# A change to a kernel

A Trainium2 kernel in raw Bass. Each change is traced through the code before it is run; then its result is given, and at the end why.

## The inputs

From the reference program:

~~~python
D_MODEL = 1024
BATCH = 1
SEQ = 512
DEPTH = 1
ROPE_THETA = 500000.0
NORM_EPS = 1e-6
BLOCK_Q = 128
MLA_HEADS = 8
MLA_NOPE_DIM = 64
MLA_ROPE_DIM = 32
MLA_QK_DIM = MLA_NOPE_DIM + MLA_ROPE_DIM
MLA_V_DIM = 64
MLA_Q_RANK = 384
MLA_KV_RANK = 256
MLA_WIDTH = MLA_HEADS * MLA_V_DIM
DIFF_HEADS = 4
DIFF_HEAD_DIM = 64
DIFF_V_DIM = 2 * DIFF_HEAD_DIM
DIFF_ROT_DIM = DIFF_HEAD_DIM // 4
DIFF_QK_WIDTH = DIFF_HEADS * 2 * DIFF_HEAD_DIM
DIFF_WIDTH = DIFF_HEADS * DIFF_V_DIM
N_BRANCHES = 2
IN_SIZES = (MLA_Q_RANK, MLA_KV_RANK, MLA_ROPE_DIM, DIFF_QK_WIDTH, DIFF_QK_WIDTH, DIFF_WIDTH, N_BRANCHES * D_MODEL)
IN_WIDTH = MLA_Q_RANK + MLA_KV_RANK + MLA_ROPE_DIM + 2 * DIFF_QK_WIDTH + DIFF_WIDTH + N_BRANCHES * D_MODEL
FFN_HIDDEN = ((-(-8 * D_MODEL // 3) + 255) // 256) * 256
CHUNK = 64
EPS = 1e-6
ATT_HEADS = 16
ATT_KV_HEADS = 2
HEAD_DIM = 64
ATT_GROUP = ATT_HEADS // ATT_KV_HEADS
ATT_WIDTH = ATT_HEADS * HEAD_DIM
KV_WIDTH = ATT_KV_HEADS * HEAD_DIM
def setup_inputs(seed=0):
    out = dict(first_inputs(seed))
    for name, value in second_inputs(seed + 1).items():
        if name != "x":
            out[name + "_2"] = value
    return out
def setup_inputs(seed=0):
    import zlib
    import numpy as np
    out = dict(_drawn_inputs(seed))
    spreads = {}
    factors = {'norm_mix_g': 3.063,
     'b_gate': 3.195,
     'mla_q_norm_g': 8.0,
     'mla_kv_norm_g': 8.0,
     'diff_lambda_k1': 8.0,
     'diff_lambda_q2': 8.0,
     'diff_subln_g': 6.647,
     'norm_ffn_g': 3.972,
     'norm_final_g': 2.842,
     'norm_g_2': 3.021,
     'b_merge_2': 24.562,
     'att_sinks_2': 64.0,
     'sg_b_2': 2.905,
     'sg_ln_g_2': 8.0,
     'sg_ln_b_2': 29.666}
    for name, (base, spread) in spreads.items():
        noise = np.random.default_rng([zlib.crc32(name.encode()), seed]).standard_normal(out[name].shape)
        drawn = base * np.exp(spread * noise) if base else spread * noise
        out[name] = __import__('jax').numpy.asarray(drawn.astype(out[name].dtype))
    for name, factor in factors.items():
        out[name] = (out[name] * factor).astype(out[name].dtype)
    return out
~~~

## The kernel

This version passes the check below. Parts that the changes do not touch are left out, as marked.

~~~python
import math
from contextlib import ExitStack
import concourse.bass as bass
from concourse import mybir
ALU = mybir.AluOpType
ACT = mybir.ActivationFunctionType
AX = mybir.AxisListType
F32 = mybir.dt.float32
F32R = mybir.dt.float32r
I32 = mybir.dt.int32
P = 128
S = 512
TT = S // P
D = 1024
KD = D // P
# ... lines 16 to 18 left out
MH, MN, MR, MV = 8, 64, 32, 64
MQ = MN + MR
QR, KVR = 384, 256
LAT = QR + KVR + MR
DH, DD, DV = 4, 64, 128
# ... lines 24 to 26 left out
AH, AG, AD = 16, 2, 64
# ... lines 28 to 30 left out
ROW0 = {}
# ... lines 32 to 39 stand in the diff
_u = 0
for _n, _c in COUNTS:
    U0[_n] = _u
# ... lines 43 to 48 left out
for _n, _c in COUNTS:
    for _i in range(_c):
# ... lines 51 to 57 left out
        elif _at == _per - 1:
            for _b in range(4):
                FULL[_g + _b // 2, _b % 2] = ("first", _first + _b + 1) if _b < 3 else ("used", len(GROUP))
            _first, _g = _first + 3, _g + 2
def group_of(u):
# ... lines 63 to 93 stand in the diff
    return 2 * (g - sum(a < g for a in ACT_FREED)) + m + 1
# ... lines 95 to 101 left out
def build(nc, A):
    with ExitStack() as ctx:
        def sem(name):
            return ctx.enter_context(nc.semaphore(name))
        def sems(names):
            return [sem(n) for n in names.split()]
        def keep(name, shape, dt=F32):
            return ctx.enter_context(nc.sbuf_tensor(name, shape, dt))
        def overlay(*tensors):
            with ExitStack() as sub:
                return [sub.enter_context(nc.sbuf_tensor(n, s, d)) for n, s, d in tensors]
# ... lines 113 to 123 left out
        assert NROWS <= 64
# ... lines 125 to 156 stand in the diff
        with ExitStack() as b2:
            def b2keep(name, shape, dt=F32):
                return b2.enter_context(nc.sbuf_tensor(name, shape, dt))
            def b2share(*tensors):
                with ExitStack() as sub:
                    return [sub.enter_context(nc.sbuf_tensor(n, s, d)) for n, s, d in tensors]
# ... lines 163 to 177 left out
        ps_s = ctx.enter_context(nc.psum_tensor("ps_s", [P, 2, S], F32))
        ps_t = ctx.enter_context(nc.psum_tensor("ps_t", [P, S], F32))
# ... lines 180 to 200 left out
        first_bank_full, bank_free, bank_free_act = sems("first_bank_full bank_free bank_free_act")
# ... lines 202 to 208 left out
        dve_chain, act_chain, pool_chain = sems("dve_chain act_chain pool_chain")
        (norm_squared, rstd_made, norm_scaled, norm_scaled_act, norm_turned, norm_hi, norm_lo) = sems(
            "norm_squared rstd_made norm_scaled norm_scaled_act norm_turned norm_hi norm_lo")
        angle_ready, sincos_made, lam_summed, lam_exp = sems("angle_ready sincos_made lam_summed lam_exp")
# ... lines 213 to 218 stand in the diff
         diff_rinv_made) = sems(
            "diff_s_full diff_max_made diff_exp_made diff_p_ready diff_t_full diff_pt_made diff_pv_done "
            "diff_rinv_made")
        (o_copied, o_squared, diff_rstd_made, o_scaled, o_turned, od_hi_made, od_made) = sems(
            "o_copied o_squared diff_rstd_made o_scaled o_turned od_hi_made od_made")
        merged, merged_hi, merged_lo, h_hi_made, h_lo_made = sems("merged merged_hi merged_lo h_hi_made h_lo_made")
# ... lines 225 to 241 left out
        wbm, wbd, wout = chunks(A["w_branch_mla"]), chunks(A["w_branch_diff"]), chunks(A["w_out"])
# ... lines 243 to 246 left out
        def unit_source(u):
# ... lines 248 to 260 left out
            if name in ("out", "wo"):
# ... lines 262 to 268 stand in the diff
            if name == "qn":
# ... lines 270 to 274 left out
            if name == "mv":
                return ukv[:, :, :, MN:MN + MV], 2, 512
# ... lines 277 to 284 stand in the diff
                m = {"att": wao, "sgo": wso}[name]
                return m[:, :, c0:c0 + w], 8, w
# ... lines 287 to 291 left out
        def _(sp):
# ... lines 293 to 300 left out
            def straight(u):
                if u >= 2:
                    sp.wait_ge(w_lo_made, u - 1)
                load(u, u % 2, *unit_source(u))
# ... lines 305 to 356 left out
                sp.dma_start(ov[:, t, :], res[:, t, :]).then_inc(out_written, 16)
# ... lines 358 to 364 stand in the diff
            pool.memset(ident[:, :], 1.0).then_inc(pool_chain, 1)
            pool.memset(tmp[:, 0, 0:P], 0.0).then_inc(pool_chain, 1)
            pool.memset(tmp[:, 1, :], 0.0).then_inc(pool_chain, 1)
# ... lines 368 to 380 left out
            G = nc.gpsimd
            linked = [4]
            def linked_after(ins):
# ... lines 384 to 389 stand in the diff
                linked_after(G.tensor_scalar(v, diff_ssq, 1.0 / DV, EPS, ALU.mult, ALU.add))
                if hd:
                    pool.wait_ge(o_scaled, TT * hd)
# ... lines 393 to 404 left out
        def _(act):
            def hi(u):
                s = u % 2
                src, k, w = unit_source(u)
                act.wait_ge(w_landed[s], landed_count(u))
                if u >= 2:
                    act.wait_ge(w_used, u - 1)
                nc.scalar.activation(w_hi[:, s, 0:k * w], stage[:, s, 0:k * w], ACT.Copy).then_inc(w_hi_made, 1)
            def bank(u, b):
                g, m = group_of(u) + b // 2, b % 2
                by, count = FULL[g, m]
                if by == "first":
                    act.wait_ge(first_bank_full, count)
                else:
                    act.wait_ge(w_used, count)
                return ps_mm[:, 2 * (g % 2) + m, :]
            def hi_half(u, h):
                s = u % 2
                src, k, w = unit_source(u)
                act.wait_ge(w_landed[s], landed_count(u))
                if u >= 2:
                    act.wait_ge(w_used, u - 1)
                n = k * w // 2
                ins = nc.scalar.activation(w_hi[:, s, h * n:(h + 1) * n], stage[:, s, h * n:(h + 1) * n], ACT.Copy)
                if h:
                    ins.then_inc(w_hi_made, 1)
            def squares(src, out, acc, signal):
                nc.scalar.activation(out, src, ACT.Square, accum_out=acc).then_inc(signal, 1)
            def norm_hi_chunk(row, base, k):
                act.wait_ge(norm_turned, base + k + 1)
                nc.scalar.activation(act_hi[:, k, :], side_bank(k), ACT.Copy,
                                     scale=col[:, ROW0[row] + k:ROW0[row] + k + 1]).then_inc(norm_hi, 1)
            def norm_hi_chunks(row, base):
# ... lines 438 to 445 stand in the diff
                                         ).then_inc(signal, 1)
# ... lines 447 to 479 left out
            act.wait_ge(bank_free, freed(2, 1))
            for t in range(TT):
                squares(lat[:, t, 0:QR], tmp[:, 0, 0:QR], ssq[:, t:t + 1], lat_squared)
# ... lines 483 to 510 stand in the diff
                    dst, i, scale = (qm, v - U0["qn"], MQ ** -0.5) if v < U0["qp"] else (km, v - U0["kn"], 1.0)
                    for m in range(2):
                        nc.scalar.activation(dst[0:MN, 4 * i + 2 * m + 1, :], bank(v, m)[MN:P, :],
                                             ACT.Copy, scale=scale).then_inc(nope_kept, 1)
                if v == U0["kn"] + 1 or v == U0["mv"]:
# ... lines 516 to 523 stand in the diff
                    nc.scalar.activation(om_hi[rr, h // 2, :], ps_o[rr, :], ACT.Copy).then_inc(o_hi_made, 1)
                if LAG <= p < NP + LAG:
# ... lines 526 to 540 left out
                                         accum_out=rsum[:, p % 4:p % 4 + 1]).then_inc(exp_made, 1)
# ... lines 542 to 554 stand in the diff
                if 0 <= hd < DH and r == 0:
                    act.wait_ge(diff_pv_done, 4 * hd + 4)
                    act.wait_ge(diff_rinv_made, hd + 1)
                    if hd:
                        act.wait_ge(o_turned, hd)
                    for t in range(TT):
                        c = 4 * (hd % 2) + t
                        nc.scalar.activation(o_sb[:, t * P:(t + 1) * P], ps_o[:, t * P:(t + 1) * P], ACT.Copy,
# ... lines 563 to 569 stand in the diff
                    q = p - LAG
# ... lines 571 to 587 left out
                if 0 <= hd < DH and r == 0:
# ... lines 589 to 596 stand in the diff
                if c >= 0:
                    act.wait_ge(merged, c + 1)
                    nc.scalar.activation(act_hi[:, c, :], gates[:, c, :], ACT.Copy, scale=0.5).then_inc(merged_hi, 1)
# ... lines 600 to 663 left out
            def z_bank(u, m):
                if u > U0["zs"]:
                    act.wait_ge(bank_free, freed(u - 1, m))
                nc.scalar.activation(tmp[:, m, :], bank(u, m), ACT.Tanh, scale=0.5
                                     ).then_inc(z_tanh, 1)
# ... lines 669 to 679 left out
            for p in range(WIN_STEPS + 1):
# ... lines 681 to 702 left out
                                             ).then_inc(win_exp_made, 1)
# ... lines 704 to 711 stand in the diff
            for i in range(4):
                u = U0["u2"] + i
                hi(u + 1)
                for m in range(2):
                    c = 2 * i + m
                    act.wait_ge(bank_free, freed(u - 1, m))
# ... lines 718 to 773 left out
        def _(dve):
# ... lines 775 to 782 left out
            def lo(u):
                s = u % 2
                src, k, w = unit_source(u)
                dve.wait_ge(w_hi_made, u + 1)
                V.tensor_tensor(w_lo[:, s, 0:k * w], stage[:, s, 0:k * w], w_hi[:, s, 0:k * w].bitcast(F32),
                                ALU.subtract).then_inc(w_lo_made, 1)
            def lo_half(u, h):
                s = u % 2
                src, k, w = unit_source(u)
                dve.wait_ge(w_hi_made, u + 1)
                n = k * w // 2
                ins = V.tensor_tensor(w_lo[:, s, h * n:(h + 1) * n], stage[:, s, h * n:(h + 1) * n],
                                      w_hi[:, s, h * n:(h + 1) * n].bitcast(F32), ALU.subtract)
                if h:
                    ins.then_inc(w_lo_made, 1)
            def bank(u, b):
                g, m = group_of(u) + b // 2, b % 2
                by, count = FULL[g, m]
                if by == "first":
                    dve.wait_ge(first_bank_full, count)
                else:
                    dve.wait_ge(w_used, count)
                return ps_mm[:, 2 * (g % 2) + m, :]
            def rsqrt_of(n, made=None, c0=0):
# ... lines 807 to 809 left out
                for step in range(3):
                    after(link(V.tensor_tensor(t, y, y, ALU.mult)))
                    after(link(V.scalar_tensor_tensor(out=t, in0=t, scalar=-0.5, in1=v, op0=ALU.mult, op1=ALU.mult)))
                    ins = V.scalar_tensor_tensor(out=y, in0=t, scalar=1.5, in1=y, op0=ALU.add, op1=ALU.mult)
# ... lines 814 to 863 left out
            for k in range(KD):
                dve.wait_ge(norm_hi, k + 1)
                if k < 4:
                    cc = slice(512 * k, 512 * k + 512)
                    ins = V.tensor_tensor(w_lo[:, 0, cc], stage[:, 0, cc], w_hi[:, 0, cc].bitcast(F32), ALU.subtract)
# ... lines 869 to 923 left out
            for t in range(TT):
                V.tensor_scalar(lat[:, t, 0:QR], lat[:, t, 0:QR], rstd[:, t:t + 1], None, ALU.mult
# ... lines 926 to 932 stand in the diff
                V.scalar_tensor_tensor(out=lt_lo[:, i, :], in0=side_bank(i), scalar=col[:, row:row + 1],
                                       in1=lt_hi[:, i, :].bitcast(F32), op0=ALU.mult, op1=ALU.subtract
# ... lines 935 to 941 stand in the diff
            t = tmp[rr, 1, :]
            after(link(V.stream_shuffle(t, src, swap16)))
            after(link(V.tensor_tensor(t, t, rope_m[rr, 1, :], ALU.mult)))
            after(link(V.tensor_tensor(tmp[rr, 0, :], src, rope_m[rr, 0, :], ALU.mult)))
# ... lines 946 to 952 stand in the diff
                t = tmp[:, m, :]
                c0 = link(V.stream_shuffle(t, src, swap))
                V.scalar_tensor_tensor(out=dst, in0=src, scalar=scale, in1=tab[:, 0, :], op0=ALU.mult, op1=ALU.mult
                                       ).then_inc(bank_free, 1)
                after(c0)
                after(link(V.scalar_tensor_tensor(out=t, in0=t, scalar=scale, in1=tab[:, 1, :], op0=ALU.mult,
                                                  op1=ALU.mult)))
                dve.wait_ge(bank_free, freed(u, m))
                if signal is not None:
                    V.tensor_tensor(dst, dst, t, ALU.add).then_inc(signal, 1)
                    dve.wait_ge(signal, count)
                else:
                    after(link(V.tensor_tensor(dst, dst, t, ALU.add)))
            for u in range(U0["qn"], U0["mv"]):
                if u != U0["kn"]:
                    lo(u + 1)
                for m in range(2):
# ... lines 970 to 975 left out
                    if u < U0["qp"]:
                        i = u - U0["qn"]
                        dve.wait_ge(nope_kept, 2 * i + m + 1)
                        V.tensor_scalar(qm[0:MN, 4 * i + 2 * m, :], src[0:MN, :], MQ ** -0.5, None, ALU.mult
                                        ).then_inc(bank_free, 1)
                    else:
                        i = u - U0["kn"]
                        dve.wait_ge(nope_kept, 4 + 2 * i + m + 1)
# ... lines 984 to 989 stand in the diff
                    n = P * (p % 4 + 1)
                    b = p % 4
                    dve.wait_ge(s_full, p + 1)
# ... lines 993 to 1002 left out
                if 1 <= p <= NP:
# ... lines 1004 to 1008 left out
# ... lines 1009 to 1040 stand in the diff
                    for e in range(2):
# ... lines 1042 to 1061 left out
                if 0 <= hd < DH and r == 2:
                    dve.wait_ge(diff_rstd_made, hd + 1)
# ... lines 1064 to 1079 stand in the diff
                                           ).then_inc(merged_lo, 1)
# ... lines 1081 to 1159 left out
            def z_bank(u, m, c, n):
                dve.wait_ge(z_tanh, n + 1)
                V.scalar_tensor_tensor(out=gu[:, c, :], in0=tmp[:, m, :], scalar=1.0, in1=bank(u, m), op0=ALU.add,
                                       op1=ALU.mult).then_inc(bank_free, 1)
# ... lines 1164 to 1188 left out
            for p in range(WIN_STEPS + 2):
# ... lines 1190 to 1221 left out
                if p >= LAG + 1 and (p - LAG - 1) % 4 == 3 and p - LAG - 1 < NP:
                    g8 = (p - LAG - 1) // 4
                    dve.wait_ge(win_pv_done, 4 * g8 + 4)
# ... lines 1225 to 1232 stand in the diff
            for i in range(4):
                u = U0["u2"] + i
                lo(u + 1)
                for m in range(2):
# ... lines 1237 to 1319 left out
        def _(pe):
# ... lines 1321 to 1392 left out
            acts_x = (act_hi, act_lo)
            def straight(u, kind, acts, a=0, b=None, chunk_waits=None, w_by_chunk=False):
                src, k, w = unit_source(u)
                g = group_of(u)
# ... lines 1397 to 1408 stand in the diff
                             start=True, stop=True)
# ... lines 1410 to 1430 left out
            turn_chunks(x_sc, 1, 0)
# ... lines 1432 to 1439 stand in the diff
                    pe.wait_ge(lat_lo, i - 3)
                for t in range(TT):
                    if i < 5:
                        ins = T.transpose(side_bank(i)[:, t * P:(t + 1) * P], lat[:, t, i * P:(i + 1) * P], ident[:, :])
# ... lines 1444 to 1451 stand in the diff
            for i in range(3):
                straight(U0["qn"] + i, "F", lat_q)
# ... lines 1454 to 1459 left out
            for p in range(MLA_STEPS):
# ... lines 1461 to 1472 left out
                if q >= 0:
# ... lines 1474 to 1476 left out
                        pe.wait_ge(pt_made, q)
# ... lines 1478 to 1484 stand in the diff
                        pe.wait_ge(bank_free, freed(U0["mv"], 3))
# ... lines 1486 to 1488 left out
                    rr = slice((h % 2) * MV, (h % 2) * MV + MV)
                    for j in range(t + 1):
# ... lines 1491 to 1500 stand in the diff
            NP = 4 * DH
            for p in range(DIFF_STEPS):
                if p < NP:
                    h, t = p // 4, p % 4
                    n = P * (t + 1)
# ... lines 1506 to 1513 stand in the diff
                if 0 <= q < NP:
# ... lines 1515 to 1518 left out
                    if q >= 7 and (q - 7) % 4 == 0:
                        pe.wait_ge(od_made, (q - 7) // 4 + 1)
# ... lines 1521 to 1527 stand in the diff
                    if t == 0 and h:
# ... lines 1529 to 1533 left out
                if q >= 6 and (q - 6) % 4 == 0:
                    hd = (q - 6) // 4
                    pe.wait_ge(o_scaled, 4 * hd + 4)
                    pe.wait_ge(diff_pt_made, min(q + 1, NP))
                    for t in range(TT):
# ... lines 1539 to 1545 stand in the diff
            turn_chunks(n_sc, 2, KD)
            uf = U0["ffn"]
            gf = group_of(uf)
            for h in range(2):
                unit(uf + h, (uf + h) % 2, (gf + h) % 2, lambda m: bank_due(gf + h, m), "F", 8, 256, acts_x,
                     chunk_waits=(norm_lo, KD) if h == 0 else None)
# ... lines 1552 to 1585 left out
            for p in range(WIN_STEPS):
# ... lines 1587 to 1605 left out
                if 0 <= q < NP:
# ... lines 1607 to 1613 left out
                    for e in range(2):
                        for kb in range(0 if q // 8 else 1, 2):
# ... lines 1616 to 1622 stand in the diff
                    pe.wait_ge(win_pt_made, min(q + 1, NP))
# ... lines 1624 to 1697 left out
~~~

## The check

Each version is built for the chip and then run in the instruction-level simulator with its race detector on. The run must end, and the outputs must be finite and agree with the reference within bounds. A version can fail by a data race, a semaphore race, a deadlock, NaN or inf, wrong values, a read of memory that it has not written, or a refusal by the build. The simulator fills memory that was never written with NaN and refuses most reads of bytes that still belong to an earlier tile.

## Change 1, to the kernel above

~~~diff
--- before.py
+++ after.py
@@ -32,8 +32,8 @@
 for _n, _c in ROWS:
     ROW0[_n] = sum(c for _, c in ROWS[:len(ROW0)])
 NROWS = sum(c for _, c in ROWS)
-COUNTS = [("lat", 3), ("gate_a", 4), ("qn", 2), ("qp", 1), ("kn", 2), ("mv", 1), ("gate_b", 4), ("dq", 2), ("dk", 2),
-          ("dv", 2), ("mrg_m", 4), ("mrg_d", 4), ("out", 4), ("ffn", 22), ("down", 12),
+COUNTS = [("lat", 3), ("dv", 2), ("qn", 2), ("qp", 1), ("kn", 2), ("mv", 1), ("dk", 2), ("dq", 2),
+          ("gate_m", 8), ("gate_b", 4), ("mrg_d", 4), ("out", 4), ("ffn", 22), ("down", 12),
           ("q2", 4), ("kv2", 1), ("za", 4), ("zs", 4), ("u2", 4), ("vs", 4), ("ga", 4), ("att", 4), ("gs", 4),
           ("sgo", 4), ("wo", 4)]
 U0 = {}
@@ -63,31 +63,39 @@
     return GROUP[u]
 def window_head(i, e):
     return 4 * (i // 2) + i % 2 + 2 * e
-ACT_FREED = ([group_of(U0[n]) + i for n in ("gate_a", "gate_b") for i in range(4)]
+ACT_FREED = ([group_of(U0[n]) + i for n in ("dk", "dq") for i in range(2)]
+             + [group_of(U0["gate_m"]) + 2 * i for i in range(4)]
+             + [group_of(U0["gate_b"]) + i for i in range(4)]
              + [group_of(U0["ffn"]) + 2 * j for j in range(KF // 2)]
              + [group_of(U0[n]) + i for n in ("za", "ga", "gs") for i in range(4)])
 LAG = 3
 class Stream:
-    def __init__(self, name, units, per, weights):
-        self.name, self.per = name, per
-        self.cuts = [units * per * sum(weights[:p]) // sum(weights) for p in range(len(weights) + 1)]
+    def __init__(self, first, per, weights):
+        self.first, self.per = first, per
+        total, begins = sum(per), [sum(per[:i]) for i in range(len(per))]
+        self.cuts = [total * sum(weights[:p]) // sum(weights) for p in range(len(weights) + 1)]
         def step_of(n):
             return next(p for p in range(len(weights)) if self.cuts[p + 1] > n)
+        self.begins = begins
         self.banks = {}
         self.starts = {}
-        for i in range(units):
-            self.starts[step_of(i * per)] = U0[name] + i
+        for i, (n0, n) in enumerate(zip(begins, per)):
+            self.starts[step_of(n0)] = first + i
             for m in range(2):
-                self.banks.setdefault(step_of(i * per + (m + 1) * per // 2 - 1) + 1, []).append((i, m))
+                self.banks.setdefault(step_of(n0 + (m + 1) * n // 2 - 1) + 1, []).append((first + i, m))
     def started(self, p):
         return self.starts.get(p)
+    def pieces(self, p):
+        a, b = self.cuts[p], self.cuts[p + 1]
+        return [(self.first + i, max(a, n0) - n0, min(b, n0 + n) - n0)
+                for i, (n0, n) in enumerate(zip(self.begins, self.per)) if a < b and n0 < b and a < n0 + n]
 MLA_STEPS = 4 * MH + LAG
-MLA_STREAM = Stream("gate_b", 4, 48, [0, 0, 1] + [2] * (MLA_STEPS - 3))
+MLA_STREAM = Stream(U0["dk"], [48] * 4, [0, 0, 1] + [2] * (MLA_STEPS - 3))
 DIFF_STEPS = 4 * DH + LAG + 4
-DIFF_STREAM = Stream("mrg_m", 4, 24, [2] * 4 * DH + [3] * LAG + [4, 4, 4, 0])
+DIFF_STREAM = Stream(U0["gate_m"] + 1, [24, 48, 24, 48, 24, 48, 24], [2] * 4 * DH + [3] * LAG + [4, 4, 4, 0])
 WIN_PIECES = 32
 WIN_STEPS = WIN_PIECES + LAG + 2
-WIN_STREAM = Stream("zs", 4, 48, [1] * WIN_STEPS)
+WIN_STREAM = Stream(U0["zs"], [48] * 4, [1] * WIN_STEPS)
 def act_freed(g, m):
     return 2 * sum(a < g for a in ACT_FREED) + m + 1
 def dve_freed(g, m):
@@ -125,32 +133,24 @@
         small = keep("small", [P, 384])
         rope2 = keep("rope2", [P, 2, S])
         tmp = keep("tmp", [P, 2, S])
-        (rope_m, rope_d, pt) = overlay(("rope_m", [P, 2, S], F32), ("rope_d", [P, 2, S], F32), ("pt", [P, 2, S], F32))
+        (rope_m, rope_d, pt, dq) = overlay(("rope_m", [P, 2, S], F32), ("rope_d", [P, 2, S], F32), ("pt", [P, 2, S], F32),
+                                           ("dq", [P, 2, S], F32))
         (p2, o_sb, o_sq) = overlay(("p2", [P, 2, S], F32), ("o_sb", [P, S], F32), ("o_sq", [P, S], F32))
         res = keep("res", [P, TT, D])
         (x_in, x_sc, rows, lamv, pos_i, pos_i2, pos_f, rt) = overlay(
             ("x_in", [P, TT, D], F32), ("x_sc", [P, TT, D], F32), ("rows", [P, P], F32), ("lamv", [P, 4, DD], F32),
             ("pos_i", [P, S], I32), ("pos_i2", [P, S], I32), ("pos_f", [P, 2, S], F32), ("rt", [P, 4, S], F32))
-        with ExitStack() as b1:
-            def b1keep(name, shape, dt=F32):
-                return b1.enter_context(nc.sbuf_tensor(name, shape, dt))
-            gates = b1keep("gates", [P, 16, S])
-            with ExitStack() as sub:
-                lt_hi = sub.enter_context(nc.sbuf_tensor("lt_hi", [P, 5, S], F32R))
-                lt_lo = sub.enter_context(nc.sbuf_tensor("lt_lo", [P, 5, S], F32R))
-            om_hi = b1keep("om_hi", [P, 4, S], F32R)
-            om_lo = b1keep("om_lo", [P, 4, S], F32R)
-            prob = b1keep("prob", [P, 4, S])
-            with ExitStack() as sub:
-                qm, km, vm = [sub.enter_context(nc.sbuf_tensor(n, s, F32)) for n, s in (
-                    ("qm", [P, MH, S]), ("km", [P, MH, S]), ("vm", [P, TT, MH * MV]))]
-            with ExitStack() as sub:
-                sub.enter_context(nc.sbuf_tensor("pad_lat", [P, MH, S], F32))
-                lat = sub.enter_context(nc.sbuf_tensor("lat", [P, TT, LAT], F32))
-            with ExitStack() as sub:
-                dq, dk, dv = [sub.enter_context(nc.sbuf_tensor(n, [P, TT, S], F32)) for n in ("dq", "dk", "dv")]
-                od_hi = sub.enter_context(nc.sbuf_tensor("od_hi", [P, DH, S], F32R))
-                od_lo = sub.enter_context(nc.sbuf_tensor("od_lo", [P, DH, S], F32R))
+        (qm, km, vm, dk, dv, om_hi, om_lo, prob, qd) = overlay(
+            ("qm", [P, MH, S], F32), ("km", [P, MH, S], F32), ("vm", [P, TT, MH * MV], F32), ("dk", [P, DH, S], F32),
+            ("dv", [P, TT, S], F32), ("om_hi", [P, 4, S], F32R), ("om_lo", [P, 4, S], F32R), ("prob", [P, 4, S], F32),
+            ("qd", [P, 2 * DH, S], F32R))
+        (kd_hi, kd_lo, gates, _, od) = overlay(
+            ("kd_hi", [P, 2 * DH, S], F32R), ("kd_lo", [P, 2 * DH, S], F32R), ("gates", [P, 8, S], F32),
+            ("pad_od", [P, 16, S], F32), ("od", [P, DH, 2, S], F32R))
+        (gates_b,) = overlay(("gates_b", [P, 8, S], F32))
+        (_, lt_hi, lt_lo, _, lat) = overlay(
+            ("pad_lt", [P, 28, S], F32), ("lt_hi", [P, 5, S], F32R), ("lt_lo", [P, 5, S], F32R),
+            ("pad_lat", [P, 2, S], F32), ("lat", [P, TT, LAT], F32))
         (h_hi, h_lo, sl, gf_b) = overlay(("h_hi", [P, KF, S], F32R), ("h_lo", [P, KF, S], F32R),
                                          ("sl", [P, 2, S], F32), ("gf_b", [P, D], F32))
         (n_sc,) = overlay(("n_sc", [P, TT, D], F32))
@@ -213,6 +213,8 @@
         (lat_squared, lat_scaled, lat_turned, lat_hi, lat_lo, kpe_spread) = sems(
             "lat_squared lat_scaled lat_turned lat_hi lat_lo kpe_spread")
         nope_kept, qp_roped, q_spread = sems("nope_kept qp_roped q_spread")
+        d_swapped, d_roped, qd_hi_made, qd_lo_made, kd_hi_made, kd_lo_made = sems(
+            "d_swapped d_roped qd_hi_made qd_lo_made kd_hi_made kd_lo_made")
         (s_full, max_made, exp_made, p_ready, t_full, pt_made, pv_done, o_hi_made, o_free) = sems(
             "s_full max_made exp_made p_ready t_full pt_made pv_done o_hi_made o_free")
         (diff_s_full, diff_max_made, diff_exp_made, diff_p_ready, diff_t_full, diff_pt_made, diff_pv_done,
@@ -262,7 +264,10 @@
                 return wide({"out": wout, "wo": wo2}[name], 512 * (i // 2), i % 2)
             if name == "down":
                 return wide(w_down, 512 * (i // 6), i % 6, DOWN_K)
-            if name == "gate_a":
+            if name == "gate_m":
+                c0 = 256 * (i // 2)
+                if i % 2:
+                    return wbm[:, :, c0:c0 + w], 4, w
                 return w_in[:, :, C_G + c0:C_G + c0 + w], 8, w
             if name == "gate_b":
                 return w_in[:, :, C_G + 1024 + c0:C_G + 1024 + c0 + w], 8, w
@@ -277,8 +282,6 @@
             if name in ("dq", "dk"):
                 b = {"dq": C_DQ, "dk": C_DK}[name]
                 return w_in[:, :, b + c0:b + c0 + w], 8, w
-            if name == "mrg_m":
-                return wbm[:, :, c0:c0 + w], 4, w
             if name == "mrg_d":
                 return wbd[:, :, c0:c0 + w], 4, w
             if name in ("att", "sgo"):
@@ -358,7 +361,7 @@
             sp.wait_ge(out_written, 16 * TT)
         def landed_count(u):
             def dmas(v):
-                return 3 if U0["qn"] <= v < U0["kn"] else 2 if U0["kn"] <= v < U0["gate_b"] else 1
+                return 3 if U0["qn"] <= v < U0["kn"] else 2 if U0["kn"] <= v < U0["dk"] else 1
             return 16 * sum(dmas(v) for v in range(u % 2, u + 1, 2))
         @block.gpsimd
         def _(pool):
@@ -384,6 +387,14 @@
                 linked[0] += 1
                 ins.then_inc(pool_chain, 1)
                 pool.wait_ge(pool_chain, linked[0])
+            for n in range(2 * DH):
+                dst = dk[:, n, :] if n < DH else dq[:, n % 2, :]
+                t = tmp[:, n % 2, :]
+                pool.wait_ge(d_swapped, n + 1)
+                pool.wait_ge(sincos_made, 2)
+                linked_after(G.tensor_tensor(dst, dst, rope_d[:, 0, :], ALU.mult))
+                linked_after(G.tensor_tensor(t, t, rope_d[:, 1, :], ALU.mult))
+                G.tensor_tensor(dst, dst, t, ALU.add).then_inc(d_roped, 1)
             v, y, t = diff_var, diff_rstd, diff_nt
             for hd in range(DH):
                 pool.wait_ge(o_squared, TT * (hd + 1))
@@ -438,8 +449,29 @@
                 for k in range(KD):
                     norm_hi_chunk(row, base, k)
             def gate_bank(u, m, c):
-                nc.scalar.activation(gates[:, c, :], bank(u, m), ACT.Tanh, scale=0.5,
+                nc.scalar.activation((gates, gates_b)[c // 8][:, c % 8, :], bank(u, m), ACT.Tanh, scale=0.5,
                                      bias=hcol[:, ROW0["b_gate"] + c:ROW0["b_gate"] + c + 1]).then_inc(bank_free_act, 1)
+            def diff_bank(u, m):
+                n = 2 * (u - U0["dk"]) + m
+                if n < DH:
+                    nc.scalar.activation(dk[:, n, :], bank(u, m), ACT.Copy).then_inc(bank_free_act, 1)
+                else:
+                    if n >= DH + 2:
+                        act.wait_ge(qd_lo_made, 2 * (n - DH - 1))
+                    nc.scalar.activation(dq[:, n % 2, :], bank(u, m), ACT.Copy, scale=DD ** -0.5
+                                         ).then_inc(bank_free_act, 1)
+            def diff_q_hi(hd):
+                act.wait_ge(d_roped, DH + hd + 1)
+                for e in range(2):
+                    rr = slice(e * DD, e * DD + DD)
+                    nc.scalar.activation(qd[rr, 2 * hd + e, :], dq[rr, hd % 2, :], ACT.Copy).then_inc(qd_hi_made, 1)
+            def diff_k_hi(hd):
+                act.wait_ge(d_roped, hd + 1)
+                act.wait_ge(s_full, 4 * MH)
+                for e in range(2):
+                    for half in range(2):
+                        nc.scalar.activation(kd_hi[half * DD:half * DD + DD, 2 * hd + e, :], dk[e * DD:e * DD + DD, hd, :],
+                                             ACT.Copy).then_inc(kd_hi_made, 1)
             def scale_tiles(out, src, c0=0, signal=norm_scaled_act):
                 for t, n in ((1, D), (3, D // 2)):
                     nc.scalar.activation(out[:, t, 0:n], src[:, t, 0:n], ACT.Copy, scale=rstd[:, c0 + t:c0 + t + 1]
@@ -483,28 +515,18 @@
                 act.wait_ge(lat_squared, 2 * t + 1)
                 squares(lat[:, t, QR:QR + KVR], tmp[:, 0, 0:KVR], ssq[:, 4 + t:5 + t], lat_squared)
                 act.wait_ge(lat_squared, 2 * t + 2)
-            for m in range(2):
-                gate_bank(3, m, m)
             hi(5)
-            for m in range(2):
-                gate_bank(4, m, 2 + m)
             for i in range(5):
                 row = ROW0["mla_q_norm_g"] + i
                 act.wait_ge(lat_turned, i + 1)
                 nc.scalar.activation(lt_hi[:, i, :], side_bank(i), ACT.Copy, scale=col[:, row:row + 1]
                                      ).then_inc(lat_hi, 1)
-            hi(6)
-            for m in range(2):
-                gate_bank(5, m, 4 + m)
-            hi(7)
-            for m in range(2):
-                gate_bank(6, m, 6 + m)
             def spread_q(h):
                 if h % 4 == 0:
                     act.wait_ge(qp_roped, h // 4 + 1)
                 nc.scalar.activation(qm[MN:MQ, h, :], prob[32 * (h % 4):32 * (h % 4) + 32, 2 + h // 4, :],
                                      ACT.Copy).then_inc(q_spread, 1)
-            for u in range(U0["qn"] + 1, U0["gate_b"] + 1):
+            for u in range(U0["qn"] + 1, U0["dk"] + 1):
                 hi(u)
                 v = u - 1
                 if v < U0["qp"] or U0["kn"] <= v < U0["mv"]:
@@ -516,8 +538,8 @@
                     for h in range(2 * (v - U0["kn"]) - 2, 2 * (v - U0["kn"])):
                         spread_q(h)
             NP = 4 * MH
-            for p in range(MLA_STEPS + 1):
-                if p > LAG and (p - LAG - 1) % 4 == 3:
+            for p in range(MLA_STEPS + 3):
+                if p > LAG and (p - LAG - 1) % 4 == 3 and p - LAG - 1 < NP:
                     h = (p - LAG - 1) // 4
                     rr = slice((h % 2) * MV, (h % 2) * MV + MV)
                     act.wait_ge(pv_done, p - LAG)
@@ -542,13 +564,20 @@
                 if p < 2:
                     spread_q(4 + 2 * p)
                     spread_q(5 + 2 * p)
-                for i, m in MLA_STREAM.banks.get(p, ()):
-                    gate_bank(U0["gate_b"] + i, m, 8 + 2 * i + m)
+                for u, m in MLA_STREAM.banks.get(p, ()):
+                    diff_bank(u, m)
+                for u, m in MLA_STREAM.banks.get(p - 2, ()):
+                    if u >= U0["dq"]:
+                        diff_q_hi(2 * (u - U0["dq"]) + m)
+                if NP < p <= NP + DH:
+                    diff_k_hi(p - NP - 1)
                 for h in range(2):
                     if MLA_STREAM.started(p - 1 - h) is not None:
                         hi_half(MLA_STREAM.started(p - 1 - h) + 1, h)
-            for u in range(U0["dq"] + 1, U0["mrg_m"] + 1):
-                hi(u)
+                if p == MLA_STEPS + 1:
+                    hi(U0["gate_m"] + 1)
+            for m in range(2):
+                gate_bank(U0["gate_m"], m, m)
             NP = 4 * DH
             for p in range(DIFF_STEPS + 1):
                 hd, r = (p - LAG - 4) // 4, (p - LAG - 4) % 4
@@ -563,7 +592,7 @@
                                              scale=diff_rinv[:, c:c + 1]).then_inc(o_copied, 1)
                 if 0 <= hd < DH and r == 3:
                     act.wait_ge(o_turned, hd + 1)
-                    nc.scalar.activation(od_hi[:, hd, :], ps_t[:, :], ACT.Copy,
+                    nc.scalar.activation(od[:, hd, 0, :], ps_t[:, :], ACT.Copy,
                                          scale=col[:, ROW0["diff_subln_g"]:ROW0["diff_subln_g"] + 1]
                                          ).then_inc(od_hi_made, 1)
                 if LAG <= p < NP + LAG:
@@ -589,8 +618,18 @@
                     for t in range(TT):
                         act.wait_ge(o_copied, 4 * hd + t + 1)
                         squares(o_sb[:, t * P:(t + 1) * P], o_sq[:, t * P:(t + 1) * P], diff_ssq[:, t:t + 1], o_squared)
+                for u, m in DIFF_STREAM.banks.get(p, ()):
+                    i = u - U0["gate_m"]
+                    if i % 2 == 0:
+                        if i == 4 and m == 0:
+                            act.wait_ge(kd_lo_made, 4 * DH)
+                        gate_bank(u, m, i + m)
                 if DIFF_STREAM.started(p - 1) is not None:
                     hi(DIFF_STREAM.started(p - 1) + 1)
+            for i in range(4):
+                hi(U0["gate_b"] + i + 1)
+                for m in range(2):
+                    gate_bank(U0["gate_b"] + i, m, 8 + 2 * i + m)
             for c in range(-1, 8):
                 if c % 2 and c < 7:
                     hi(U0["mrg_d"] + (c + 1) // 2 + 1)
@@ -704,8 +743,8 @@
                 if p >= 1 and (p - 1) % 4 == 3 and p - 1 < NP:
                     act.wait_ge(sink_diff, (p - 1) // 4 + 1)
                     nc.scalar.activation(esink, dsink, ACT.Exp).then_inc(sink_exp, 1)
-                for i, m in WIN_STREAM.banks.get(p, ()):
-                    z_bank(U0["zs"] + i, m)
+                for u, m in WIN_STREAM.banks.get(p, ()):
+                    z_bank(u, m)
                 for h in range(2):
                     if WIN_STREAM.started(p - 1 - h) is not None:
                         hi_half(WIN_STREAM.started(p - 1 - h) + 1, h)
@@ -926,7 +965,7 @@
                                 ).then_inc(lat_scaled, 1)
                 V.tensor_scalar(lat[:, t, QR:QR + KVR], lat[:, t, QR:QR + KVR], rstd[:, 4 + t:5 + t], None, ALU.mult
                                 ).then_inc(lat_scaled, 1)
-            lo(5)
+            lo(U0["qn"])
             for i in range(5):
                 row = ROW0["mla_q_norm_g"] + i
                 dve.wait_ge(lat_hi, i + 1)
@@ -935,7 +974,6 @@
                                        ).then_inc(lat_lo, 1)
             swap16 = [i ^ 16 for i in range(32)]
             swap8 = [i ^ 8 if i < 16 else i for i in range(32)]
-            lo(6)
             dve.wait_ge(lat_turned, 6)
             rr = slice(MN, MQ)
             src = side_bank(5)[MN:MQ, :]
@@ -946,7 +984,9 @@
             after(link(V.tensor_tensor(tmp[rr, 0, :], tmp[rr, 0, :], t, ALU.add)))
             for h in range(MH):
                 V.tensor_copy(km[MN:MQ, h, :], tmp[rr, 0, :]).then_inc(kpe_spread, 1)
-            lo(7)
+            dve.wait_ge(sincos_made, 3)
+            for t in range(TT):
+                V.tensor_copy(dv[:, t, :], bank(U0["dv"] + 1, t)).then_inc(bank_free, 1)
             dve.wait_ge(kpe_spread, MH)
             def rope_bank(u, m, dst, tab, swap, scale=1.0, signal=None, count=None):
                 src = bank(u, m)
@@ -984,6 +1024,19 @@
                         V.tensor_copy(km[0:MN, 4 * i + 2 * m, :], src[0:MN, :]).then_inc(bank_free, 1)
             for t in range(TT):
                 V.tensor_copy(vm[:, t, :], bank(U0["mv"], t)).then_inc(bank_free, 1)
+            def diff_q_lo(hd):
+                for e in range(2):
+                    rr, other = slice(e * DD, e * DD + DD), slice((1 - e) * DD, (1 - e) * DD + DD)
+                    dve.wait_ge(qd_hi_made, 2 * hd + e + 1)
+                    V.tensor_tensor(qd[other, 2 * hd + e, :], dq[rr, hd % 2, :], qd[rr, 2 * hd + e, :].bitcast(F32),
+                                    ALU.subtract).then_inc(qd_lo_made, 1)
+            def diff_k_lo(hd):
+                for e in range(2):
+                    rr = slice(e * DD, e * DD + DD)
+                    for half in range(2):
+                        dve.wait_ge(kd_hi_made, 4 * hd + 2 * e + 2)
+                        V.tensor_tensor(kd_lo[half * DD:half * DD + DD, 2 * hd + e, :], dk[rr, hd, :],
+                                        kd_hi[rr, 2 * hd + e, :].bitcast(F32), ALU.subtract).then_inc(kd_lo_made, 1)
             NP = 4 * MH
             for p in range(MLA_STEPS + 3):
                 if p < NP:
@@ -1009,32 +1062,37 @@
                     V.tensor_scalar(prob[:, b, 0:n], prob[:, b, 0:n], rinv[:, b:b + 1], None, ALU.mult
                                     ).then_inc(p_ready, 1)
                 if p < 2:
-                    lo_half(U0["gate_b"], p)
+                    lo_half(U0["dk"], p)
+                for u, m in MLA_STREAM.banks.get(p, ()):
+                    n = 2 * (u - U0["dk"]) + m
+                    dve.wait_ge(bank_free_act, act_freed(group_of(u), m))
+                    if n >= 2:
+                        dve.wait_ge(d_roped, n - 1)
+                    V.stream_shuffle(tmp[:, n % 2, :], dk[:, n, :] if n < DH else dq[:, n % 2, :], swap8
+                                     ).then_inc(d_swapped, 1)
+                for u, m in MLA_STREAM.banks.get(p - 2, ()):
+                    if u >= U0["dq"]:
+                        diff_q_lo(2 * (u - U0["dq"]) + m)
+                if NP < p <= NP + DH:
+                    diff_k_lo(p - NP - 1)
                 for h in range(2):
                     if MLA_STREAM.started(p - 3 - h) is not None:
                         lo_half(MLA_STREAM.started(p - 3 - h) + 1, h)
-            for name, dst in (("dq", dq), ("dk", dk)):
-                for i in range(2):
-                    u = U0[name] + i
-                    lo(u + 1)
-                    for m in range(2):
-                        rope_bank(u, m, dst[:, 2 * i + m, :], rope_d, swap8, DD ** -0.5 if name == "dq" else 1.0)
-            for i in range(2):
-                u = U0["dv"] + i
-                lo(u + 1)
-                for t in range(TT if i else 0):
-                    V.tensor_copy(dv[:, t, :], bank(u, t)).then_inc(bank_free, 1)
-            def gated(u, m, c):
-                V.scalar_tensor_tensor(out=gates[:, c, :], in0=gates[:, c, :], scalar=1.0, in1=bank(u, m),
+                if p == MLA_STEPS + 1:
+                    lo(U0["gate_m"] + 1)
+            def gated(u, m, c, gate_unit):
+                dve.wait_ge(bank_free_act, act_freed(group_of(gate_unit), m))
+                g = (gates, gates_b)[c // 8][:, c % 8, :]
+                V.scalar_tensor_tensor(out=g, in0=g, scalar=1.0, in1=bank(u, m),
                                        op0=ALU.add, op1=ALU.mult).then_inc(bank_free, 1)
             NP = 4 * DH
             for p in range(DIFF_STEPS + 1):
                 hd, r = (p - LAG - 4) // 4, (p - LAG - 4) % 4
                 if 0 <= hd < DH and r == 3:
                     dve.wait_ge(od_hi_made, hd + 1)
-                    V.scalar_tensor_tensor(out=od_lo[:, hd, :], in0=ps_t[:, :],
+                    V.scalar_tensor_tensor(out=od[:, hd, 1, :], in0=ps_t[:, :],
                                            scalar=col[:, ROW0["diff_subln_g"]:ROW0["diff_subln_g"] + 1],
-                                           in1=od_hi[:, hd, :].bitcast(F32), op0=ALU.mult, op1=ALU.subtract
+                                           in1=od[:, hd, 0, :].bitcast(F32), op0=ALU.mult, op1=ALU.subtract
                                            ).then_inc(od_made, 1)
                 if p < NP:
                     n = P * (p % 4 + 1)
@@ -1064,16 +1122,20 @@
                     for t in range(TT):
                         V.tensor_scalar(o_sb[:, t * P:t * P + P], o_sb[:, t * P:t * P + P], diff_rstd[:, t:t + 1], None,
                                         ALU.mult).then_inc(o_scaled, 1)
-                for i, m in DIFF_STREAM.banks.get(p, ()):
-                    gated(U0["mrg_m"] + i, m, 2 * i + m)
+                for u, m in DIFF_STREAM.banks.get(p, ()):
+                    i = u - U0["gate_m"]
+                    if i % 2:
+                        gated(u, m, i - 1 + m, u - 1)
                 if DIFF_STREAM.started(p - 2) is not None:
                     lo(DIFF_STREAM.started(p - 2) + 1)
+            for i in range(4):
+                lo(U0["gate_b"] + i + 1)
             for c in range(-1, 8):
                 if c >= 0:
                     u, m = U0["mrg_d"] + c // 2, c % 2
-                    gated(u, m, 8 + c)
+                    gated(u, m, 8 + c, U0["gate_b"] + c // 2)
                     dve.wait_ge(bank_free, freed(u, m))
-                    V.tensor_tensor(gates[:, c, :], gates[:, c, :], gates[:, 8 + c, :], ALU.add).then_inc(merged, 1)
+                    V.tensor_tensor(gates[:, c, :], gates[:, c, :], gates_b[:, c, :], ALU.add).then_inc(merged, 1)
                     dve.wait_ge(merged_hi, c + 1)
                     V.scalar_tensor_tensor(out=act_lo[:, c, :], in0=gates[:, c, :], scalar=0.5,
                                            in1=act_hi[:, c, :].bitcast(F32), op0=ALU.mult, op1=ALU.subtract
@@ -1225,8 +1287,9 @@
                     V.tensor_tensor(a_tok[:, g8 % 2, :].rearrange("p (h n) -> p h n", h=8),
                                     ps_o[:, :].rearrange("p (h n) -> p h n", h=8),
                                     rden2.unsqueeze(2).broadcast_to([P, 8, AD]), ALU.mult).then_inc(a_kept, 1)
-                for i, m in WIN_STREAM.banks.get(p, ()):
-                    z_bank(U0["zs"] + i, m, 2 * i + m, 2 * i + m)
+                for u, m in WIN_STREAM.banks.get(p, ()):
+                    n = 2 * (u - U0["zs"]) + m
+                    z_bank(u, m, n, n)
                 for h in range(2):
                     if WIN_STREAM.started(p - 3 - h) is not None:
                         lo_half(WIN_STREAM.started(p - 3 - h) + 1, h)
@@ -1397,12 +1460,8 @@
                 unit(u, u % 2, g % 2, lambda m: bank_due(g, m), kind, k, w, acts, a, b,
                      chunk_waits=chunk_waits, w_by_chunk=w_by_chunk)
             def stream(st, p, acts):
-                a, b = st.cuts[p], st.cuts[p + 1]
-                while a < b:
-                    i = a // st.per
-                    e = min(b, (i + 1) * st.per)
-                    straight(U0[st.name] + i, "F", acts, a - i * st.per, e - i * st.per)
-                    a = e
+                for u, a, b in st.pieces(p):
+                    straight(u, "F", acts(u), a, b)
             def keep_warm(n):
                 for _ in range(n):
                     T.matmul(ps_o[:, :], ident_r[:, :], window_r[:, :, :].rearrange("p e n -> p (e n)"),
@@ -1432,8 +1491,7 @@
             wide_unit(0, acts_x, chunk_waits=(norm_lo, 0), w_by_chunk=True)
             wide_unit(1, acts_x, chunk_waits=(norm_lo, 0))
             straight(2, "T", acts_x)
-            straight(3, "F", acts_x)
-            straight(4, "F", acts_x)
+            wide_unit(U0["dv"], acts_x)
             pe.wait_ge(lat_scaled, 2 * TT)
             for i in range(6):
                 if i >= 4:
@@ -1444,8 +1502,7 @@
                     else:
                         ins = T.transpose(side_bank(i)[0:MQ, t * P:(t + 1) * P], lat[:, t, LAT - MQ:LAT], ident[:, :])
                 ins.then_inc(lat_turned, 1)
-            straight(5, "F", acts_x)
-            straight(6, "F", acts_x)
+            wide_unit(U0["dv"] + 1, acts_x)
             lat_q = (lt_hi[:, 0:3, :], lt_lo[:, 0:3, :])
             lat_kv = (lt_hi[:, 3:5, :], lt_lo[:, 3:5, :])
             pe.wait_ge(lat_lo, 5)
@@ -1478,7 +1535,7 @@
                     for j in range(t + 1):
                         ins = T.transpose(ps_t[:, j * P:(j + 1) * P], prob[:, q % 4, j * P:(j + 1) * P], ident[:, :])
                     ins.then_inc(t_full, 1)
-                stream(MLA_STREAM, p, acts_x)
+                stream(MLA_STREAM, p, lambda u: acts_x)
                 if q >= 0:
                     h, t = q // 4, q % 4
                     if q == 0:
@@ -1491,10 +1548,7 @@
                         ins = T.matmul(ps_o[rr, t * P:(t + 1) * P], vm[:, j, h * MV:(h + 1) * MV],
                                        pt[:, q % 2, j * P:(j + 1) * P], start=(j == 0), stop=(j == t))
                     ins.then_inc(pv_done, 1)
-            for i in range(4):
-                straight(U0["dq"] + i, "F", acts_x)
-            for i in range(2):
-                wide_unit(U0["dv"] + i, acts_x)
+            straight(U0["gate_m"], "F", acts_x)
             pe.wait_ge(bank_free, freed(U0["dv"] + 1, 3))
             pe.wait_ge(o_free, MH)
             om = (om_hi, om_lo)
@@ -1506,8 +1560,12 @@
                     for e in range(2):
                         if p >= 1:
                             pe.wait_ge(diff_exp_made, 2 * (p - 1) + e + 1)
-                        rr = slice(e * DD, e * DD + DD)
-                        T.matmul(ps_s[:, e, 0:n], dq[rr, h, t * P:(t + 1) * P], dk[rr, h, 0:n], start=True, stop=False)
+                        if t == 0 and e == 0:
+                            pe.wait_ge(qd_lo_made, 2 * h + 2)
+                            pe.wait_ge(kd_lo_made, 4 * h + 4)
+                        for k in (kd_hi, kd_lo):
+                            T.matmul(ps_s[:, e, 0:n], qd[:, 2 * h + e, t * P:(t + 1) * P], k[:, 2 * h + e, 0:n],
+                                     start=(k is kd_hi), stop=False)
                         T.matmul(ps_s[:, e, n - P:n], ident_r[:, :], causal_r[:, :], start=False, stop=True
                                  ).then_inc(diff_s_full, 1)
                 q = p - LAG
@@ -1521,7 +1579,7 @@
                     for j in range(t + 1):
                         ins = T.transpose(ps_t[:, j * P:(j + 1) * P], prob[:, q % 4, j * P:(j + 1) * P], ident[:, :])
                     ins.then_inc(diff_t_full, 1)
-                stream(DIFF_STREAM, p, om)
+                stream(DIFF_STREAM, p, lambda u: om if (u - U0["gate_m"]) % 2 else acts_x)
                 if 0 <= q < NP:
                     h, t = q // 4, q % 4
                     pe.wait_ge(diff_pt_made, q + 1)
@@ -1539,7 +1597,10 @@
                         ins = T.transpose(ps_t[:, t * P:(t + 1) * P], o_sb[:, t * P:(t + 1) * P], ident[:, :])
                     ins.then_inc(o_turned, 1)
             for i in range(4):
-                straight(U0["mrg_d"] + i, "F", (od_hi, od_lo), chunk_waits=(od_made, 0) if i == 0 else None)
+                straight(U0["gate_b"] + i, "F", acts_x)
+            pe.wait_ge(od_made, DH)
+            for i in range(4):
+                straight(U0["mrg_d"] + i, "F", (od[:, :, 0, :], od[:, :, 1, :]))
             for i in range(4):
                 wide_unit(U0["out"] + i, acts_x, chunk_waits=(merged_lo, 0) if i < 2 else None)
             keep_warm(6)
@@ -1616,7 +1677,7 @@
                             c = (2 * e + kb) * P
                             ins = T.transpose(ps_t[:, c:c + P], prob2[:, q % 4, c:c + P], ident[:, :])
                     ins.then_inc(win_t_full, 1)
-                stream(WIN_STREAM, p, acts_x)
+                stream(WIN_STREAM, p, lambda u: acts_x)
                 if q >= 4 and q % 4 == 0:
                     g8 = (q - 4) // 4
                     pe.wait_ge(a_kept, g8 + 1)
~~~

### Trace

1. Hunks in order.
- COUNTS: gate_a and mrg_m become gate_m (8 units, gate and merge alternating). The order is now lat 0-2, dv 3-4, qn 5-6, qp 7, kn 8-9, mv 10, dk 11-12, dq 13-14, gate_m 15-22, gate_b 23-26, mrg_d 27-30, out 31.
- ACT_FREED and Stream: per-unit lengths, plus `pieces`.
- Memory: new overlays with dq, dk, qd, kd_hi, kd_lo, gates, gates_b and od.
- Semaphores: d_swapped, d_roped, and qd and kd hi/lo.
- unit_source and landed_count: gate_m sources, new bound "dk".
- Pool: rope of dk and dq. ACT: diff_bank, diff_q_hi, diff_k_hi and moved gate banks. DVE: dv copies moved early, shuffles, lo parts and gated. PE: dv early, stacked scores, streams with mixed operands.

2. Space. First overlay: 16+16+8+8+8+8+8+8+16 = 96 KiB. Second: 16+16+16+32+16 = 96. The h_hi group, if KF is 22, is 44+44+4+4 = 96, and the old nest also reached 96. rope_m, rope_d, pt and dq are 16 KiB beneath res, which is 16 KiB. No growth.

3. Offsets in KiB: qm 0, km 16, vm 32, dk 40, dv 48, om_hi 56, om_lo 64, prob 72, qd 80; kd_hi 0, kd_lo 16, gates 32, od 80; gates_b 0; lt_hi 56, lt_lo 66-76, lat 80-90.5. Does kd_hi overwrite live qm? `act.wait_ge(s_full, 4 * MH)` is 32, all scores. kd_lo follows kd_hi_made. Gates c=0..3 cover vm, and their banks fill after PE's last MLA product; c=4 begins at dk, guarded by `act.wait_ge(kd_lo_made, 4 * DH)` = 16, exactly four increments per head. od of head hd takes the bytes of qd of head hd, written only after o_turned for that head. gates_b over kd_hi needs unit 23, which PE issues after the scores; the skill's TensorE page says matmuls complete in program order.

4. dv over rt (41.5-49.5): `dve.wait_ge(sincos_made, 3)` precedes the copies. The increments of sincos_made are in left-out lines.

5. Pool rope. n=0: DVE shuffles dk[0] into tmp[0], d_swapped 1; Pool multiplies both with chain waits, then adds, d_roped 1. n=2 reuses tmp[0] after `d_roped` >= 1. dq slots: n=6 waits qd_lo_made 2, which is head 0 complete; n=7 waits 4. Orders hold.

6. MLA stream: 192 pieces, weight sum 65. Banks fall at steps 7, 11, 15, 19, 23, 27, 31, 35. diff_q_hi runs at 25, 29, 33, 37, inside range(38) on ACT and DVE. n=6 at step 31 needs the lo part made at 25. Unit 16 is split at step 36 after w_used 15, and unit 14 ends at PE step 34. No cycle there.

7. Operands. kd_lo reads dk[rr] and kd_hi[rr], same start partition; qd lo reads dq[rr] and qd[rr], likewise. Contraction over 128 partitions gives (q_hi+q_lo)·k_hi, then the same with k_lo; start is true only for kd_hi. PE waits qd_lo_made 2h+2 and kd_lo_made 4h+4. Legal and right.

8. Diff stream: lengths [24,48,24,48,24,48,24], begins 0, 24, 72, 96, 144, 168, 216, total 240, weight sum 32+9+12 = 53. Cuts: cut[3]=27, cut[9]=81, cut[11]=99, cut[16]=7680//53=144, cut[17]=8400//53=158, cut[18]=9120//53=172, cut[21]=221. Starts: unit 16 at 0, 17 at 2, 18 at 8, 19 at 10, 20 at 16, 21 at 17, 22 at 20. ACT runs hi(u+1) one step after unit u starts and DVE runs lo(u+1) two steps after. So lo(17) is at DVE 2, lo(18) 4, lo(19) 10, lo(20) 12, lo(21) 18, lo(22) 19, lo(23) 22.

9. Is lo(21) too late? PE needs unit 21 in step 17: pieces(17) gives unit 20 from 14 to 24 and unit 21 from 0 to 4. A later DVE step is harmless unless DVE needs something that PE issues after that stream call.

10. DVE step 18: hd = 11//4 = 2, r = 3. The body opens with `dve.wait_ge(od_hi_made, hd + 1)`, that is 3. ACT at p=18, r=3 makes it after `act.wait_ge(o_turned, hd + 1)`, also 3. On PE the third o_turned comes at `(q - 6) % 4 == 0` with q=14, p=17. That block stands after `stream(DIFF_STREAM, p, ...)` of the same step 17. So lo(21), at the end of DVE step 18, follows o_turned 3, which follows PE's first four pieces of unit 21.

11. Do those four pieces need w_lo? The body of `unit` is left out. A unit of 8 chunks has 48 pieces: 2 banks, 8 chunks, 3 products. Printed calls give chunk_waits as (norm_lo, KD) or (norm_lo, 0), one lo signal per chunk with no separate hi signal, and the DVE loop makes w_lo for unit 0 chunk by chunk beside norm_hi. That fits a chunk-outer order, three products per chunk, so pieces 0..3 hold a w_lo product. The printed lines do not prove it; were all hi products first, step 17 would need only hi(21), which ACT makes at step 17.

12. Close call at the other starts. lo(17) at DVE 2: DVE needs only PE's step 2 scores, which precede the stream. lo(19) at DVE 10 (hd=0, r=3) needs o_turned 1 from PE step 9, while unit 19 starts at 10. Only unit 21 closes a cycle. In the old even stream (96 pieces) starts were 0, 6, 13, 18, never adjacent, so lo always came in time.

13. Could another line make lo(21) sooner? The DVE loop calls lo only through `DIFF_STREAM.started(p - 2)`; started(16) = 20 is seen at p=18 only. Issue order within DVE puts the od_hi_made wait first. Nothing printed breaks the chain.

14. The rest: gated indices i-1+m and gate unit u-1 match; gate_b gives 8+2i+m; hi and lo reach 24..27 in the loops after; landed_count keeps two DMAs for 8-10.

15. Weighing: memory reuse and values hold by the printed lines. The one fault found is the cycle PE step 17 (unit 21 needs w_lo_made 22) → DVE step 18 → od_hi_made 3 → ACT → o_turned 3 → PE step 17 after the stream. It occurs on every schedule if an early piece uses w_lo, which the per-chunk waits suggest. The expected result is a deadlock.

Verdict before the run: it deadlocks (chance of passing: 22 in 100).

### Result

The version deadlocked.

~~~text
DeadlockException: Deadlock detected!
simulate(): machine quiescent with 8 timeline(s) still parked — deadlock:
  Core 0: DVE waits for ACT, ACT waits for PE, PE waits for DVE.
  The program has branches, so an instruction said to be still to come may never run.
  Core 0: DVE is stuck at I-2852 (TensorScalarPtr, kernel.py:1093): od_hi_made (Sem180) is 2 and must be >= 3. ACT I-1121 (Activation, kernel.py:595) would add 1, but ACT is stuck at it; 1 more instruction would add to it.
  Core 0: ACT is stuck at I-1121 (Activation, kernel.py:595): o_turned (Sem179) is 2 and must be >= 3. PE I-5593 (Matmult, kernel.py:1597) would add 1, but comes 12 instructions after I-5579, where PE is stuck; 1 more instruction would add to it.
  Core 0: PE is stuck at I-5579 (EventSemaphore, just before kernel.py:1416): w_lo_made (Sem103) is 21 and must be >= 22. DVE I-2857 (TensorTensor, kernel.py:826) would add 1, but comes 3 instructions after I-2852, where DVE is stuck; 68 more instructions would add to it.
  Core 0: SP is stuck at I-125 (DMACopy, kernel.py:303): w_lo_made (Sem103) is 21 and must be >= 22. DVE I-2857 (TensorTensor, kernel.py:826) would add 1, but comes 3 instructions after I-2852, where DVE is stuck; 68 more instructions would add to it.
  Core 0: PL is stuck at I-466 (TensorScalarPtr, kernel.py:401): o_squared (Sem176) is 12 and must be >= 16. ACT I-1136 (Activation, kernel.py:443) would add 1, but comes 10 instructions after I-1121, where ACT is stuck; 3 more instructions would add to it
~~~

## Trying a fix

Steps 9 to 13 found this ring. DVE holds at `od_hi_made` 2 of 3, ACT at `o_turned` 2 of 3, PE at `w_lo_made` 21 of 22. A repair must place `lo(21)` ahead of DVE step 18's opening wait; `started(p - 1)` does so for every start.

~~~diff
--- before.py
+++ after.py
@@ -1127,6 +1127,6 @@
                     if i % 2:
                         gated(u, m, i - 1 + m, u - 1)
-                if DIFF_STREAM.started(p - 2) is not None:
-                    lo(DIFF_STREAM.started(p - 2) + 1)
+                if DIFF_STREAM.started(p - 1) is not None:
+                    lo(DIFF_STREAM.started(p - 1) + 1)
             for i in range(4):
                 lo(U0["gate_b"] + i + 1)
~~~

`lo(21)` now ends DVE step 17. It needs `hi(21)` at the end of ACT step 17, whose `w_used` 20 comes with PE step 15, so PE step 17 can finish. The other lo calls fall at 1, 3, 9, 11, 18 and 21, each after its hi. New risk: DVE now waits for the same ACT step, whose left-out waits likely need no later DVE step. A race over the reused memory could still show, yet a pass is more likely. Chance of passing: 77 in 100.

The patched version passed the check.

The run confirms the cause: with the one call moved, all diff steps end and the check passes; the patched version was not run on a chip. The patch cures the fault and leaves the change whole. It gives up slack: DVE now waits for ACT's `hi` before its next step, one step sooner at each start. The forecast guessed at left-out waits of ACT, marked as likely; no deadlock came of them. Its "must" was too strong: step weights that start unit 21 one step later would also take PE's need for `lo(21)` out of step 17 (not run).

## Why change 1 failed

The rule is that each engine issues in its own order and holds at its wait, so work that PE needs inside a step must not stand in another engine's order behind a wait that PE satisfies only after that work. It comes from the code's order and the message. The same `started(p - 2)` line stood before, protected by starts at 0, 6, 13 and 18. A chip would hang too (not run): the Trainium skill's page on hangs names unsatisfiable semaphore waits as a cause.

The trace in hindsight. The verdict before the run was right. Steps 8 to 10 decided it, and their recounted starts and step numbers hold.

Step 11 rested on the left-out body of `unit`. The result settles its doubt: PE needs w_lo of unit 21 before the step's `o_turned` transposes. Step 4 rested on left-out increments of `sincos_made`. The patched version leaves that wait and the overlays alone and passed with no race reported, so the doubt did no harm here.

To carry over. When the unit lengths or the step weights of a stream change, recompute each unit's start step. Check that the engine preparing its weights reaches that work without a wait that the consuming engine satisfies only after it has used those weights.
